# Weight-stream prefetch: a start helper, used for the first blocks, inside the fetch call and at the start of the even output projection

A Trainium2 kernel in Tile, reviewed for correctness before it was run.

## The reference

~~~python
import jax, jax.numpy as jnp
from jax import lax
import numpy as np
D_MODEL = 1024
BATCH = 1
SEQ = 1024
DEPTH = 2
EPS_RMS = 1e-6
EPS_LN = 1e-5
W_CONV = D_MODEL
CONV_K = 31
W_POOL = D_MODEL
POOL_WINDOWS = (2, 4, 8, 16)
POOL_GROUPS = len(POOL_WINDOWS)
POOL_GW = W_POOL // POOL_GROUPS
W_EVEN_IN = 3 * W_CONV + 2 * W_POOL
W_EVEN_MIX = W_CONV + W_POOL
LRU_HEADS = 12
LRU_HD = 128
W_LRU = LRU_HEADS * LRU_HD
LRU_CONV_K = 4
LRU_C = 8.0
N_EVEN = (DEPTH + 1) // 2
N_ODD = DEPTH // 2
kernel_name = "hybrid_conv_pool_rglru_trunk"
def rmsnorm(x, g):
    xf = x.astype(jnp.float32)
    y = xf * lax.rsqrt(jnp.mean(xf * xf, axis=-1, keepdims=True) + EPS_RMS)
    return (y * g.astype(jnp.float32)).astype(x.dtype)
def layernorm(x, g, b):
    xf = x.astype(jnp.float32)
    mu = jnp.mean(xf, axis=-1, keepdims=True)
    var = jnp.mean(jnp.square(xf - mu), axis=-1, keepdims=True)
    y = (xf - mu) * lax.rsqrt(var + EPS_LN)
    return (y * g.astype(jnp.float32) + b.astype(jnp.float32)).astype(x.dtype)
def causal_depthwise_conv(x, w, b):
    k = w.shape[0]
    y = lax.conv_general_dilated(
        x, w[:, None, :].astype(x.dtype), window_strides=(1,), padding=[(k - 1, 0)],
        dimension_numbers=("NWC", "WIO", "NWC"), feature_group_count=x.shape[-1])
    return y + b.astype(x.dtype)
def multiscale_pool_diff(v):
    bsz, t, _ = v.shape
    vf = v.astype(jnp.float32)
    cs_pad = jnp.pad(jnp.cumsum(vf, axis=1), ((0, 0), (1, 0), (0, 0)))
    pos = jnp.arange(1, t + 1, dtype=jnp.float32)
    outs = []
    for g, w in enumerate(POOL_WINDOWS):
        seg = cs_pad[:, :, g * POOL_GW:(g + 1) * POOL_GW]
        upper = seg[:, 1:]
        lower = jnp.pad(seg[:, :t - w + 1], ((0, 0), (w - 1, 0), (0, 0)))
        cnt = jnp.minimum(pos, jnp.float32(w))[None, :, None]
        outs.append((upper - lower) / cnt)
    return jnp.concatenate(outs, axis=-1) - vf
def even_mixer(h, w_in, conv_w, conv_b, ln_g, ln_b, pool_w, pool_b, pool_scale, w_out):
    bsz, t, _ = h.shape
    p = jnp.einsum("btd,dn->btn", h, w_in)
    a_val, a_glu, a_gate, b_val, b_gate = jnp.split(
        p, [W_CONV, 2 * W_CONV, 3 * W_CONV, 3 * W_CONV + W_POOL], axis=-1)
    u = a_val * jax.nn.sigmoid(a_glu)
    u = causal_depthwise_conv(u, conv_w, conv_b)
    u = jax.nn.silu(layernorm(u, ln_g, ln_b))
    ya = u * jax.nn.silu(a_gate)
    d = multiscale_pool_diff(b_val).reshape(bsz, t, POOL_GROUPS, POOL_GW)
    d = jnp.einsum("btgc,gce->btge", d, pool_w.astype(jnp.float32)) + pool_b.astype(jnp.float32)
    yb = (d.reshape(bsz, t, W_POOL) * pool_scale.astype(jnp.float32)).astype(h.dtype)
    yb = yb * jax.nn.silu(b_gate)
    y = jnp.concatenate([ya, yb], axis=-1)
    return jnp.einsum("btn,nd->btd", y, w_out)
def _lin_combine(c1, c2):
    a1, b1 = c1
    a2, b2 = c2
    return a1 * a2, a2 * b1 + b2
def odd_mixer(h, w_in, conv_w, conv_b, w_rg, b_rg, w_ig, b_ig, lam, w_out):
    bsz, t, _ = h.shape
    p = jnp.einsum("btd,dn->btn", h, w_in)
    xr, gate = jnp.split(p, [W_LRU], axis=-1)
    xc = causal_depthwise_conv(xr, conv_w, conv_b)
    xh = xc.reshape(bsz, t, LRU_HEADS, LRU_HD)
    r = jax.nn.sigmoid(jnp.einsum("bthi,hij->bthj", xh, w_rg).reshape(bsz, t, W_LRU).astype(jnp.float32)
                       + b_rg.astype(jnp.float32))
    i = jax.nn.sigmoid(jnp.einsum("bthi,hij->bthj", xh, w_ig).reshape(bsz, t, W_LRU).astype(jnp.float32)
                       + b_ig.astype(jnp.float32))
    log_a = -LRU_C * r * jax.nn.softplus(-lam.astype(jnp.float32))
    a = jnp.exp(log_a)
    mult = jnp.sqrt(-jnp.expm1(2.0 * log_a))
    bterm = mult * (i * xc.astype(jnp.float32))
    _, hs = lax.associative_scan(_lin_combine, (a, bterm), axis=1)
    y = hs.astype(h.dtype) * jax.nn.silu(gate)
    return jnp.einsum("btn,nd->btd", y, w_out)
def setup_inputs(seed: int = 0) -> dict:
    key = jax.random.key(seed)
    ks = iter(jax.random.split(key, 32))
    f32 = jnp.float32
    def nrm(shape, scale):
        return jax.random.normal(next(ks), shape, f32) * scale
    x = jax.random.normal(next(ks), (BATCH, SEQ, D_MODEL), f32)
    a0 = jax.random.uniform(next(ks), (N_ODD, W_LRU), f32, 0.9, 0.999)
    s = a0 ** (1.0 / LRU_C)
    lru_lambda = jnp.log(s) - jnp.log1p(-s)
    return {
        "x": x,
        "norm_even": 1.0 + nrm((N_EVEN, D_MODEL), 0.02),
        "w_in_even": nrm((N_EVEN, D_MODEL, W_EVEN_IN), D_MODEL ** -0.5),
        "conv_a_w": nrm((N_EVEN, CONV_K, W_CONV), CONV_K ** -0.5),
        "conv_a_b": nrm((N_EVEN, W_CONV), 0.01),
        "ln_a_g": 1.0 + nrm((N_EVEN, W_CONV), 0.02),
        "ln_a_b": nrm((N_EVEN, W_CONV), 0.01),
        "pool_w": nrm((N_EVEN, POOL_GROUPS, POOL_GW, POOL_GW), POOL_GW ** -0.5),
        "pool_b": nrm((N_EVEN, POOL_GROUPS, POOL_GW), 0.01),
        "pool_scale": 1.0 + nrm((N_EVEN, W_POOL), 0.1),
        "w_out_even": nrm((N_EVEN, W_EVEN_MIX, D_MODEL), W_EVEN_MIX ** -0.5),
        "norm_odd": 1.0 + nrm((N_ODD, D_MODEL), 0.02),
        "w_in_odd": nrm((N_ODD, D_MODEL, 2 * W_LRU), D_MODEL ** -0.5),
        "conv_c_w": nrm((N_ODD, LRU_CONV_K, W_LRU), LRU_CONV_K ** -0.5),
        "conv_c_b": nrm((N_ODD, W_LRU), 0.01),
        "w_rg": nrm((N_ODD, LRU_HEADS, LRU_HD, LRU_HD), LRU_HD ** -0.5),
        "b_rg": nrm((N_ODD, W_LRU), 0.01),
        "w_ig": nrm((N_ODD, LRU_HEADS, LRU_HD, LRU_HD), LRU_HD ** -0.5),
        "b_ig": nrm((N_ODD, W_LRU), 0.01),
        "lru_lambda": lru_lambda,
        "w_out_odd": nrm((N_ODD, W_LRU, D_MODEL), W_LRU ** -0.5),
        "final_norm": 1.0 + nrm((D_MODEL,), 0.02),
    }
def reference(x, norm_even, w_in_even, conv_a_w, conv_a_b, ln_a_g, ln_a_b, pool_w, pool_b,
              pool_scale, w_out_even, norm_odd, w_in_odd, conv_c_w, conv_c_b, w_rg, b_rg,
              w_ig, b_ig, lru_lambda, w_out_odd, final_norm):
    h = x
    for layer in range(DEPTH):
        if layer % 2 == 0:
            j = layer // 2
            h = h + even_mixer(rmsnorm(h, norm_even[j]), w_in_even[j], conv_a_w[j], conv_a_b[j],
                               ln_a_g[j], ln_a_b[j], pool_w[j], pool_b[j], pool_scale[j],
                               w_out_even[j])
        else:
            j = layer // 2
            h = h + odd_mixer(rmsnorm(h, norm_odd[j]), w_in_odd[j], conv_c_w[j], conv_c_b[j],
                              w_rg[j], b_rg[j], w_ig[j], b_ig[j], lru_lambda[j], w_out_odd[j])
    return rmsnorm(h, final_norm)
_drawn_inputs = setup_inputs
def setup_inputs(seed=0):
    import zlib
    import numpy as np
    out = dict(_drawn_inputs(seed))
    spreads = {}
    factors = {'norm_even': 4.422,
     'conv_a_b': 8.0,
     'ln_a_g': 8.0,
     'ln_a_b': 32.417,
     'pool_b': 8.0,
     'norm_odd': 6.427,
     'b_rg': 64.0,
     'b_ig': 51.345,
     'final_norm': 7.475,
     'conv_c_b': 8.0}
    for name, (base, spread) in spreads.items():
        noise = np.random.default_rng([zlib.crc32(name.encode()), seed]).standard_normal(out[name].shape)
        drawn = base * np.exp(spread * noise) if base else spread * noise
        out[name] = __import__('jax').numpy.asarray(drawn.astype(out[name].dtype))
    for name, factor in factors.items():
        out[name] = (out[name] * factor).astype(out[name].dtype)
    return out
~~~

## The kernel before

This version passed the check below.

~~~python
from collections import deque
from contextlib import ExitStack
import concourse.bass as bass
import concourse.tile as tile
from concourse import mybir
from concourse.masks import make_identity
from concourse._compat import with_exitstack
F32 = mybir.dt.float32
F32R = mybir.dt.float32r
AF = mybir.ActivationFunctionType
ALU = mybir.AluOpType
P = 128
T = 1024
D = 1024
H = 512
NK = D // P
NT = T // P
NL = 12
CONV_K = 31
WINS = (2, 4, 8, 16)
EPS_RMS = 1e-6
EPS_LN = 1e-5
MM_US = 0.2157
class Flow:
    def __init__(self):
        self.now = 0.0
        self.live = []
        self.back = deque()
        self.dve = None
        self.busy = False
    def spawn(self, gen):
        task = [gen, self.now]
        self.live.append(task)
        return task
    def step(self, task):
        try:
            t = next(task[0])
            task[1] = self.now if t is None else t
        except StopIteration:
            self.live = [x for x in self.live if x is not task]
    def alive(self, task):
        return any(x is task for x in self.live)
    def need(self, task):
        while self.alive(task):
            self.step(task)
    def fill(self, left=None):
        while self.back and (self.dve.clock < self.now + 0.8 if left is None else len(self.back) > left):
            self.back.popleft()()
    def tick(self):
        if self.busy:
            return
        self.busy = True
        for task in list(self.live):
            if task[1] <= self.now and self.alive(task):
                self.step(task)
        self.fill()
        self.busy = False
class Engine:
    SETS = {AF.Sigmoid: ("sigmoid",), AF.Silu: ("silu",), AF.Exp: ("exp",), AF.Sqrt: ("sqrt",),
            AF.Tanh: ("exp", "sigmoid", "silu")}
    def __init__(self, flow, eng, scalar):
        self.flow, self.eng, self.scalar = flow, eng, scalar
        self.clock = 0.0
        self.last = None
        self.table = None
    def cost(self, name, kw):
        n = 1
        for d in kw["out"].shape[1:]:
            n *= d
        if not self.scalar:
            rate = {"tensor_scalar": 0.62, "tensor_copy": 0.62, "scalar_tensor_tensor": 1.06}.get(name, 1.0)
            return 0.07 + n / 960 * rate
        sets = self.SETS.get(kw.get("func"))
        us = 0.17 + n / 1400 + 0.09 * sum(not isinstance(kw.get(x, 0.0), float) for x in ("scale", "bias"))
        if sets and self.table not in sets:
            self.table = sets[0]
            us += 1.28
        return us
    def __getattr__(self, name):
        f = getattr(self.eng, name)
        def call(**kw):
            self.clock = max(self.clock, self.flow.now) + self.cost(name, kw)
            o = kw["out"].tensor
            if o is self.last and not self.scalar:
                self.clock += 0.11
            self.last = o
            f(**kw)
            return self.clock + 0.2
        return call
@with_exitstack
def kernel_body(
    ctx: ExitStack,
    tc: tile.TileContext,
    x, norm_even, w_in_even, conv_a_w, conv_a_b, ln_a_g, ln_a_b, pool_w, pool_b, pool_scale,
    w_out_even, norm_odd, w_in_odd, conv_c_w, conv_c_b, w_rg, b_rg, w_ig, b_ig, lru_lambda,
    w_out_odd, final_norm, out,
):
    nc = tc.nc
    flow = Flow()
    act, dve = Engine(flow, nc.scalar, True), Engine(flow, nc.vector, False)
    flow.dve = dve
    spawn, need = flow.spawn, flow.need
    x, out = x[0], out[0]
    w_in_even, w_out_even, pool_w = w_in_even[0], w_out_even[0], pool_w[0]
    w_in_odd, w_out_odd = w_in_odd[0], w_out_odd[0]
    w_rg, w_ig = w_rg[0], w_ig[0]
    const = ctx.enter_context(tc.tile_pool(name="const", bufs=1))
    main = ctx.enter_context(tc.tile_pool(name="main", bufs=44))
    wpool = ctx.enter_context(tc.tile_pool(name="wpool", bufs=3))
    psum = ctx.enter_context(tc.tile_pool(name="psum", bufs=8, space=bass.MemoryType.PSUM))
    dram = ctx.enter_context(tc.tile_pool(name="dram", bufs=1, space=bass.MemoryType.DRAM))
    ctx.enter_context(tc.manual_schedule())
    def new(name, dt=F32, shape=(P, T)):
        return main.tile(list(shape), dt, tag="m", name=name)
    def bank(name):
        return psum.tile([P, H], F32, tag="ps", name=name)
    def banks(name):
        return [bank(f"{name}{q}") for q in range(2)]
    def f32(ap):
        return ap.bitcast(F32)
    def qs(q):
        return slice(q * H, (q + 1) * H)
    def blk(j):
        return slice(j * P, (j + 1) * P)
    def halves(hi, lo):
        return [(hi[:, qs(q)], lo[:, qs(q)]) for q in range(2)]
    def split(src, hi, lo, pool=False):
        yield act.copy(out=hi, in_=src)
        if pool:
            nc.gpsimd.tensor_tensor(out=lo, in0=src, in1=f32(hi), op=ALU.subtract)
            return
        yield dve.tensor_tensor(out=lo, in0=src, in1=f32(hi), op=ALU.subtract)
    def mm(ps, a, b, start, stop):
        nc.tensor.matmul(out=ps, lhsT=a, rhs=b, start=start, stop=stop)
        flow.now += MM_US * b.shape[-1] / 512
    def mm3(ps, a, b, start, stop):
        mm(ps, a[0], b[0], start, False)
        mm(ps, a[1], b[0], False, False)
        mm(ps, a[0], b[1], False, stop)
        flow.tick()
    def transpose(ps, src, idn):
        nc.tensor.transpose(out=ps, in_=src, identity=idn)
        flow.now += MM_US / 2
    def col_block(w, row, col):
        return w[row:row + D, col:col + P].rearrange("(k p) n -> p k n", p=P)
    def row_block(w, row, n, cols):
        return w[row:row + n * P, cols].rearrange("(k p) n -> p k n", p=P)
    order_a = []
    for g in range(4):
        i, j = 2 * g, 2 * g + 1
        order_a += [("glu", i), ("val", i)] + ([("bg", i - 1)] if g else [])
        order_a += [("glu", j), ("val", j), ("bv", i), ("bv", j), ("ag", g), ("bg", i), ("pool", g)]
    order_a += [("bg", NK - 1)] + [("ag", i) for i in range(4, NK)]
    order_c = [("X", 0), ("X", 1), ("X", 2), ("R", 0), ("G", 0), ("R", 1)]
    for i in range(3, NL):
        order_c += [("X", i), ("G", i - 2), ("R", i - 1)]
    order_c += [("G", NL - 2), ("R", NL - 1), ("G", NL - 1)]
    stream = []
    base = {"val": 0, "glu": D, "ag": 2 * D, "bv": 3 * D, "bg": 4 * D}
    for kind, i in order_a:
        if kind != "pool":
            stream.append((f"{kind}{i}", col_block(w_in_even, 0, base[kind] + i * P), NK, P))
    for part in ("b", "a"):
        for d in range(NK):
            stream.append((f"o{part}{d}", col_block(w_out_even, D if part == "b" else 0, d * P), NK, P))
    for kind, i in order_c:
        if kind != "R":
            stream.append((f"{kind}{i}", col_block(w_in_odd, 0, i * P + (NL * P if kind == "G" else 0)), NK, P))
    for dh in range(2):
        for k in range(0, NL, 2):
            stream.append((f"wf{dh}_{k}", row_block(w_out_odd, k * P, 2, qs(dh)), 2, H))
    w_state = {"next": 0, "loaded": 0}
    w_raw, w_view, w_task, w_started = {}, {}, {}, set()
    def cut(t, a, b):
        return t[:, :a * b].rearrange("p (a b) -> p a b", a=a)
    def w_tiles(n):
        name, src, a, b = stream[n]
        if n < len(stream) - 1:
            hl = [wpool.tile([P, T], F32R, tag=f"w_{z}", name=f"{name}_{z}") for z in ("hi", "lo")]
        else:
            hl = [new(f"{name}_{z}", F32R) for z in ("hi", "lo")]
        w_view[n] = [cut(t, a, b) for t in hl]
        return [t[:, :a * b] for t in hl]
    def w_split(n):
        name, src, a, b = stream[n]
        hi, lo = w_tiles(n)
        yield from split(w_raw.pop(n)[:, :a * b], hi, lo, True)
    def w_load(n):
        name, src, a, b = stream[n]
        hi, lo = w_tiles(n)
        nc.gpsimd.dma_start(out=w_view[n][0], in_=src)
        yield flow.now + 4.5
        yield act.activation(out=lo, in_=f32(hi), func=AF.Copy, scale=-1.0)
        nc.gpsimd.dma_start(out=w_view[n][1], in_=src, accum_op=ALU.add)
    def w_ahead(n):
        while w_state["loaded"] < min(n, 2):
            k = w_state["loaded"]
            name, src, a, b = stream[k]
            w_raw[k] = new(f"{name}_raw")
            nc.sync.dma_start(out=cut(w_raw[k], a, b), in_=src)
            w_state["loaded"] += 1
    def w_want(n):
        if n < len(stream) and n not in w_task:
            w_task[n] = spawn((w_split if n < 2 else w_load)(n))
    def w_get(name, ahead=True):
        n = w_state["next"]
        assert stream[n][0] == name, (stream[n][0], name)
        w_state["next"] += 1
        w_want(n)
        need(w_task[n])
        if ahead:
            for k in (n + 1, n + 2):
                w_want(k)
                flow.step(w_task[k]) if k in w_task and flow.alive(w_task[k]) and k not in w_started else None
                w_started.add(k)
        return w_view.pop(n)
    aux_view, aux_task = {}, {}
    def aux(name, srcs, a, b):
        raw = new(f"{name}_raw")
        m = a // len(srcs)
        for n, src in enumerate(srcs):
            nc.sync.dma_start(out=cut(raw, a, b)[:, n * m:(n + 1) * m, :], in_=src)
        yield flow.now + 4.0
        if 2 * a * b <= T:
            both = new(f"{name}_hl", F32R)
            hi, lo = both[:, :a * b], both[:, a * b:2 * a * b]
        else:
            hi, lo = new(f"{name}_hi", F32R), new(f"{name}_lo", F32R)
        aux_view[name] = [cut(t, a, b) for t in (hi, lo)]
        yield from split(raw[:, :a * b], hi[:, :a * b], lo[:, :a * b])
    def aux_want(name, srcs, a, b):
        aux_task[name] = spawn(aux(name, srcs, a, b))
    def aux_get(name):
        need(aux_task[name])
        return aux_view.pop(name)
    ident = const.tile([P, P], F32, name="ident")
    make_identity(nc, ident)
    ones_r = const.tile([P, P], F32R, name="ones_r")
    ones = new("ones", shape=(P, P))
    nc.vector.memset(ones, 1.0)
    dve.tensor_copy(out=ones_r, in_=ones)
    inv_pos = const.tile([P, 16], F32, name="inv_pos")
    for j in range(16):
        nc.gpsimd.memset(inv_pos[:, j:j + 1], 1.0 / (j + 1))
    eps_c = {}
    for n, e in enumerate((EPS_RMS, EPS_LN)):
        eps_c[e] = const.tile([P, 1], F32, name=f"eps{n}")
        nc.vector.memset(eps_c[e], e)
    V_NE, V_CB, V_LG, V_LB, V_PB, V_PS, V_NO = range(7)
    vecs = [norm_even, conv_a_b, ln_a_g, ln_a_b, pool_b.rearrange("o g c -> o (g c)"), pool_scale, norm_odd]
    U_W, U_CB, U_BR, U_BI, U_LAM = 0, 4, 5, 6, 7
    NU = 8
    vec = const.tile([P, 7 * NK], F32, name="vec")
    cw = const.tile([P, CONV_K * NK], F32, name="cw")
    vec2 = const.tile([P, NU * NL], F32, name="vec2")
    psb = const.tile([P, NK], F32, name="psb")
    sp8 = const.tile([P, 2, NL], F32, name="sp8")
    def col(v, k):
        return vec[:, v * NK + k:v * NK + k + 1]
    def col2(u, i):
        return vec2[:, u * NL + i:u * NL + i + 1]
    def rstd_small(ms, n, eps, name):
        v = const.tile([P, n], F32, name=f"{name}_v")
        r = const.tile([P, n], F32, name=f"{name}_r")
        q = const.tile([P, n], F32, name=f"{name}_q")
        act.activation(out=q, in_=ms, func=AF.Sqrt, scale=1.0 / D, bias=eps_c[eps])
        dve.tensor_scalar(out=v, in0=ms, scalar1=1.0 / D, scalar2=eps, op0=ALU.mult, op1=ALU.add)
        dve.reciprocal(out=r, in_=q)
        if n == 1:
            dve.scalar_tensor_tensor(out=q, in0=v, scalar=r, in1=r, op0=ALU.mult, op1=ALU.mult)
        else:
            dve.tensor_tensor(out=q, in0=r, in1=r, op=ALU.mult)
            dve.tensor_tensor(out=q, in0=q, in1=v, op=ALU.mult)
        dve.tensor_scalar(out=q, in0=q, scalar1=-0.5, scalar2=1.5, op0=ALU.mult, op1=ALU.add)
        dve.tensor_tensor(out=r, in0=r, in1=q, op=ALU.mult)
        return r
    hT = [halves(new(f"h{k}H", F32R), new(f"h{k}L", F32R)) for k in range(NK)]
    rows = new("rows")[:, :H].rearrange("p (s c) -> p s c", s=4)
    xs = [new(f"x{j}") for j in range(NT)]
    def load_x(j):
        nc.sync.dma_start(out=xs[j], in_=x[blk(j), :])
    def load_vec(i):
        nc.sync.dma_start(out=rows[i * NK:(i + 1) * NK, 0, :], in_=vecs[i][0].rearrange("(k p) -> k p", p=P))
    load_x(0)
    load_x(1)
    load_vec(0)
    load_x(2)
    load_x(3)
    w_ahead(1)
    load_x(4)
    load_x(5)
    w_ahead(2)
    load_x(6)
    load_x(7)
    for i in range(1, 7):
        load_vec(i)
    cwr = conv_a_w[0].rearrange("s (k p) -> (s k) p", p=P)
    nc.sync.dma_start(out=rows[:124, 1, :], in_=cwr[:124])
    nc.sync.dma_start(out=rows[:124, 2, :], in_=cwr[124:])
    nc.sync.dma_start(out=rows[:4 * NL, 3, :], in_=conv_c_w[0].rearrange("s (k p) -> (s k) p", p=P))
    for i, v in enumerate((conv_c_b, b_rg, b_ig, lru_lambda)):
        nc.sync.dma_start(out=rows[(4 + i) * NL:(5 + i) * NL, 3, :], in_=v[0].rearrange("(k p) -> k p", p=P))
    ss = const.tile([P, NT], F32, name="ss")
    def x_square(j):
        junk = new(f"junk{j}")
        act.activation(out=junk, in_=xs[j], func=AF.Square, accum_out=ss[:, j:j + 1])
    def x_scale(js):
        n, m = len(js), ss[:, js[0]:js[-1] + 1]
        v, q, r, u = [const.tile([P, n], F32, name=f"x{js[0]}_{z}") for z in "vqru"]
        act.activation(out=q, in_=m, func=AF.Sqrt, scale=1.0 / D, bias=eps_c[EPS_RMS])
        dve.tensor_scalar(out=v, in0=m, scalar1=1.0 / D, scalar2=EPS_RMS, op0=ALU.mult, op1=ALU.add)
        dve.reciprocal(out=r, in_=q)
        if n == 1:
            dve.scalar_tensor_tensor(out=u, in0=v, scalar=r, in1=r, op0=ALU.mult, op1=ALU.mult)
        else:
            dve.tensor_tensor(out=u, in0=r, in1=r, op=ALU.mult)
            dve.tensor_tensor(out=u, in0=u, in1=v, op=ALU.mult)
        dve.tensor_scalar(out=u, in0=u, scalar1=-0.5, scalar2=1.5, op0=ALU.mult, op1=ALU.add)
        for n, j in enumerate(js):
            dve.tensor_scalar(out=xs[j], in0=xs[j], scalar1=r[:, n:n + 1], scalar2=u[:, n:n + 1],
                              op0=ALU.mult, op1=ALU.mult)
    def x_turn(q, j, pks):
        for k in pks:
            transpose(pks[k][:, blk(j % 4)], xs[j][:, blk(k)], ident)
    def x_evac(q, k, ps):
        hi, lo = hT[k][q]
        act.activation(out=hi, in_=ps, func=AF.Copy, scale=col(V_NE, k))
        dve.scalar_tensor_tensor(out=lo, in0=ps, scalar=col(V_NE, k), in1=f32(hi), op0=ALU.mult,
                                 op1=ALU.subtract)
    act.activation(out=ss[:, 0:1], in_=ident[:, 0:1], func=AF.Sqrt)
    x_square(0)
    x_scale((0,))
    x_square(1)
    pv = bank("pv")
    transpose(pv[:, :NK], rows[:NK, 0, :], ident[:NK, :NK])
    act.copy(out=vec[:, :NK], in_=pv[:, :NK])
    pks = {k: bank(f"tx0{k}") for k in range(NK)}
    for j in (1, 2, 3):
        if j > 1:
            x_square(j)
        x_scale((j,))
    for j in range(4):
        x_turn(0, j, pks)
    w_want(0)
    need(w_task[0])
    for k in range(NK):
        x_evac(0, k, pks[k])
        if k == 3:
            w_want(1)
            need(w_task[1])
    x_square(4)
    wg0 = w_get("glu0", False)
    wv0 = w_get("val0", False)
    x_square(5)
    x_scale((4, 5))
    x_square(6)
    x_square(7)
    x_scale((6, 7))
    def vecs_turn():
        pv = bank("pv2")
        transpose(pv[:, 0:7 * NK], rows[:7 * NK, 0, :], ident[:7 * NK, :7 * NK])
        transpose(pv[:, P:P + 124], rows[:124, 1, :], ident[:124, :124])
        transpose(pv[:, 2 * P:2 * P + 124], rows[:124, 2, :], ident[:124, :124])
        transpose(pv[:, 3 * P:3 * P + NU * NL], rows[:NU * NL, 3, :], ident[:NU * NL, :NU * NL])
        act.copy(out=vec[:, NK:], in_=pv[:, NK:7 * NK])
        act.copy(out=cw[:, :124], in_=pv[:, P:P + 124])
        act.copy(out=cw[:, 124:], in_=pv[:, 2 * P:2 * P + 124])
        act.copy(out=vec2, in_=pv[:, 3 * P:3 * P + NU * NL])
        dve.tensor_tensor(out=psb, in0=vec[:, V_PB * NK:(V_PB + 1) * NK],
                          in1=vec[:, V_PS * NK:(V_PS + 1) * NK], op=ALU.mult)
    def proj_some(ps, w, rhs, q, ks):
        for k in ks:
            mm3(ps[q], (w[0][:, k, :], w[1][:, k, :]), rhs[k][q], k == 0, k == NK - 1)
    def proj_half(ps, w, rhs, q):
        proj_some(ps, w, rhs, q, range(NK))
    def proj(name, rhs):
        w = w_get(name)
        ps = banks(f"{name}_ps")
        for q in range(2):
            proj_half(ps, w, rhs, q)
        return ps
    gate_d = dram.tile([NK, P, T], F32, name="gate_d")
    c = [None] * NK
    yb = [None] * NK
    us = [None] * NK
    sg_glu = [None] * NK
    dd = [None] * NK
    conv_in = [0]
    def conv_op(i, s):
        def emit():
            w = cw[:, (CONV_K - 1 - s) * NK + i:(CONV_K - 1 - s) * NK + i + 1]
            dve.scalar_tensor_tensor(out=c[i][:, s:], in0=us[i][:, :T - s], scalar=w, in1=c[i][:, s:],
                                     op0=ALU.mult, op1=ALU.add)
        return emit
    lnsum = [None]
    def add_sum(i):
        if lnsum[0] is None:
            lnsum[0] = new("lnsum")
            dve.tensor_tensor(out=lnsum[0], in0=c[i - 1], in1=c[i], op=ALU.add)
        else:
            for k in (i - 1, i):
                dve.tensor_tensor(out=lnsum[0], in0=lnsum[0], in1=c[k], op=ALU.add)
    def post_glu(i, ps, qq=(0, 1)):
        if 0 in qq:
            sg_glu[i] = new(f"sg{i}")
        for q in qq:
            t = act.activation(out=sg_glu[i][:, qs(q)], in_=ps[q], func=AF.Sigmoid)
        yield t
    def post_val(i, ps):
        us[i] = new(f"u{i}")
        for q in range(2):
            t = dve.tensor_tensor(out=us[i][:, qs(q)], in0=ps[q], in1=sg_glu[i][:, qs(q)], op=ALU.mult)
        yield t
        c[i] = new(f"c{i}")
        w = cw[:, (CONV_K - 1) * NK + i:(CONV_K - 1) * NK + i + 1]
        yield act.activation(out=c[i], in_=us[i], func=AF.Identity, scale=w, bias=col(V_CB, i))
        mine = [conv_op(i, s) for s in range(1, CONV_K)]
        other = [flow.back.pop() for _ in range(min(len(flow.back), CONV_K - 1))][::-1] if i % 2 else []
        for n in range(max(len(mine), len(other))):
            flow.back.extend(other[n:n + 1] + mine[n:n + 1])
        conv_in[0] += 1
        if i % 2:
            flow.back.append(lambda: add_sum(i))
    def post_bv(i, ps, w):
        vp = new(f"vp{i}")
        for q in range(2):
            t = act.copy(out=vp[:, qs(q)], in_=ps[q])
        yield t
        cur, sh = vp, 1
        while sh < w:
            nx = new(f"dbl{i}_{sh}")
            dve.tensor_copy(out=nx[:, :sh], in_=cur[:, :sh])
            yield dve.tensor_tensor(out=nx[:, sh:], in0=cur[:, sh:], in1=cur[:, :T - sh], op=ALU.add) - 0.2
            cur, sh = nx, 2 * sh
        head = slice(0, w - 1)
        dve.tensor_tensor(out=cur[:, head], in0=cur[:, head], in1=inv_pos[:, head], op=ALU.mult)
        dve.tensor_tensor(out=cur[:, head], in0=cur[:, head], in1=vp[:, head], op=ALU.subtract)
        yield dve.scalar_tensor_tensor(out=cur[:, w - 1:], in0=cur[:, w - 1:], scalar=1.0 / w,
                                       in1=vp[:, w - 1:], op0=ALU.mult, op1=ALU.subtract)
        dh, dl = new(f"dh{i}", F32R), new(f"dl{i}", F32R)
        dd[i] = halves(dh, dl)
        yield from split(cur, dh, dl)
    def post_bg(i, ps):
        sg = new(f"sbg{i}")
        for q in range(2):
            t = act.activation(out=sg[:, qs(q)], in_=ps[q], func=AF.Silu)
        yield t
        while pool_task[i] is None or flow.alive(pool_task[i]):
            yield
        yield dve.tensor_tensor(out=yb[i], in0=yb[i], in1=sg, op=ALU.mult)
    def post_pool(i, ps):
        yb[i] = new(f"yb{i}")
        for q in range(2):
            t = act.activation(out=yb[i][:, qs(q)], in_=ps[q], func=AF.Identity, scale=col(V_PS, i),
                               bias=psb[:, i:i + 1])
        yield t
    def post_ag(i, ps):
        sg = new(f"sag{i}")
        for q in range(2):
            t = act.activation(out=sg[:, qs(q)], in_=ps[q], func=AF.Silu)
        yield t
        nc.scalar.dma_start(out=gate_d[i], in_=sg)
    def small_sum(ps, sh, sl):
        for j in range(NT):
            o = ps[:, 2 * j:2 * j + 2]
            mm(o, sh[:, blk(j)], ones_r[:, :2], True, False)
            mm(o, sl[:, blk(j)], ones_r[:, :2], False, True)
        return ps[:, :2 * NT].rearrange("p (j two) -> p j two", two=2)[:, :, 0]
    def over_part(ps, sh, sl):
        for q in range(2):
            mm(ps[q], ones_r, sh[:, qs(q)], True, False)
            mm(ps[q], ones_r, sl[:, qs(q)], False, True)
    def spread_rstd(total, eps, name, dst):
        sh, sl = new(f"{name}_sh", F32R), new(f"{name}_sl", F32R)
        yield from split(total, sh, sl)
        ps = bank(f"{name}_sum")
        ms = small_sum(ps, sh, sl)
        yield flow.now + 0.2
        r = rstd_small(ms, NT, eps, name)
        dg = new(f"{name}_dg")
        yield 0.6 + dve.tensor_tensor(out=dg.rearrange("p (j t) -> p j t", j=NT),
                                      in0=ident.unsqueeze(1).to_broadcast([P, NT, P]),
                                      in1=r.unsqueeze(2).to_broadcast([P, NT, P]), op=ALU.mult)
        dh, dl = new(f"{name}_dh", F32R), new(f"{name}_dl", F32R)
        yield from split(dg, dh, dl)
        ps = banks(f"{name}_bc")
        over_part(ps, dh, dl)
        yield flow.now + 0.2
        for q in range(2):
            t = act.copy(out=dst[:, qs(q)], in_=ps[q])
        yield t
    ya = [None] * NK
    def layer_norm():
        while conv_in[0] < NK or flow.back:
            yield
        t = dve.clock + 0.3
        ssum = lnsum[0]
        sh, sl = new("ln_sh", F32R), new("ln_sl", F32R)
        yield t
        yield from split(ssum, sh, sl)
        yield dve.clock + 0.5
        ps = banks("mean")
        over_part(ps, sh, sl)
        yield flow.now + 0.2
        mu = new("mu")
        for q in range(2):
            t = act.activation(out=mu[:, qs(q)], in_=ps[q], func=AF.Copy, scale=1.0 / D)
        yield t
        qsum = new("lnq")
        sq = {}
        for i in range(NK + 2):
            if i < NK:
                t = dve.tensor_tensor(out=c[i], in0=c[i], in1=mu, op=ALU.subtract)
            if 1 <= i <= NK:
                sq[i - 1] = qsum if i == 1 else new(f"lnsq{i - 1}")
                t2 = act.activation(out=sq[i - 1], in_=c[i - 1], func=AF.Square)
            if i >= 3:
                t = dve.tensor_tensor(out=qsum, in0=qsum, in1=sq.pop(i - 2), op=ALU.add)
            yield t - 0.2
        rstd = new("ln_rstd")
        yield from spread_rstd(qsum, EPS_LN, "ln", rstd)
        ag = {}
        hl = {}
        for i in range(NK + 4):
            if i < NK:
                ag[i] = new(f"agr{i}")
                nc.sync.dma_start(out=ag[i], in_=gate_d[i])
                t = dve.tensor_tensor(out=c[i], in0=c[i], in1=rstd, op=ALU.mult)
            if 1 <= i <= NK:
                t2 = act.activation(out=c[i - 1], in_=c[i - 1], func=AF.Silu, scale=col(V_LG, i - 1),
                                    bias=col(V_LB, i - 1))
            if 2 <= i <= NK + 1:
                t = dve.tensor_tensor(out=c[i - 2], in0=c[i - 2], in1=ag.pop(i - 2), op=ALU.mult)
            if 3 <= i <= NK + 2:
                n = i - 3
                hl[n] = new(f"yaH{n}", F32R), new(f"yaL{n}", F32R)
                t2 = act.copy(out=hl[n][0], in_=c[n])
            if i >= 4:
                n = i - 4
                t = dve.tensor_tensor(out=hl[n][1], in0=c[n], in1=f32(hl[n][0]), op=ALU.subtract)
                ya[n] = halves(*hl[n])
            yield t - 0.2
    def softplus8():
        lam = vec2[:, U_LAM * NL:(U_LAM + 1) * NL]
        la, e, s, s2, pl = [const.tile([P, NL], F32, name=f"sp_{n}") for n in range(5)]
        act.activation(out=la, in_=lam, func=AF.Abs)
        yield act.activation(out=e, in_=la, func=AF.Exp, scale=-1.0)
        dve.tensor_scalar(out=s, in0=e, scalar1=2.0, scalar2=None, op0=ALU.add)
        dve.reciprocal(out=s, in_=s)
        dve.tensor_tensor(out=s, in0=s, in1=e, op=ALU.mult)
        dve.tensor_tensor(out=s2, in0=s, in1=s, op=ALU.mult)
        dve.tensor_scalar(out=pl, in0=s2, scalar1=1.0 / 17, scalar2=1.0 / 15, op0=ALU.mult, op1=ALU.add)
        for n in (13, 11, 9, 7, 5, 3, 1):
            dve.tensor_tensor(out=pl, in0=pl, in1=s2, op=ALU.mult)
            dve.tensor_scalar(out=pl, in0=pl, scalar1=1.0 / n, scalar2=None, op0=ALU.add)
        dve.tensor_tensor(out=pl, in0=pl, in1=s, op=ALU.mult)
        dve.tensor_scalar(out=la, in0=lam, scalar1=-1.0, scalar2=0.0, op0=ALU.mult, op1=ALU.max)
        dve.tensor_scalar(out=la, in0=la, scalar1=8.0, scalar2=None, op0=ALU.mult)
        dve.tensor_scalar(out=pl, in0=pl, scalar1=16.0, scalar2=None, op0=ALU.mult)
        dve.tensor_tensor(out=sp8[:, 0, :], in0=pl, in1=la, op=ALU.add)
        yield dve.tensor_scalar(out=sp8[:, 1, :], in0=sp8[:, 0, :], scalar1=-1.0, scalar2=None, op0=ALU.mult)
    ln = spawn(layer_norm())
    bv_task, glu_task, pool_task = [None] * NK, [None] * NK, [None] * NK
    bg_task = [None] * NK
    for kind, i in order_a:
        if kind == "glu" and i == 0:
            ps, psv = banks("glu0_ps"), banks("val0_ps")
            proj_some(ps, wg0, hT, 0, range(NK))
            proj_some(psv, wv0, hT, 0, range(6))
            pks = {k: bank(f"tx1{k}") for k in range(4)}
            for j in range(4, NT):
                x_turn(1, j, pks)
            proj_some(psv, wv0, hT, 0, range(6, NK))
            for k in range(4):
                x_evac(1, k, pks[k])
            glu_task[0] = spawn(post_glu(0, ps, (0,)))
            proj_some(ps, wg0, hT, 1, range(4))
            pks = {k: bank(f"tx1{k}") for k in range(4, NK)}
            for j in range(4, NT):
                x_turn(1, j, pks)
            proj_some(psv, wv0, hT, 1, range(4))
            for k in range(4, NK):
                x_evac(1, k, pks[k])
            vecs_turn()
            proj_some(ps, wg0, hT, 1, range(4, NK))
            w_want(2)
            need(w_task[2])
            need(glu_task[0])
            glu_task[0] = spawn(post_glu(0, ps, (1,)))
            proj_some(psv, wv0, hT, 1, range(4, NK))
        elif kind == "glu":
            ps = proj(f"glu{i}", hT)
            flow.fill(CONV_K if i % 2 else 2 * CONV_K)
            glu_task[i] = spawn(post_glu(i, ps))
        elif kind == "val":
            ps = proj(f"val{i}", hT) if i else psv
            need(glu_task[i])
            spawn(post_val(i, ps))
        elif kind == "bv":
            if i % 2:
                g = i // 2
                aux_want(f"pw{g}", [pool_w[g].rearrange("(k p) e -> p k e", p=P)], 2, 256)
            bv_task[i] = spawn(post_bv(i, proj(f"bv{i}", hT), WINS[i // 2]))
        elif kind == "bg":
            bg_task[i] = spawn(post_bg(i, proj(f"bg{i}", hT)))
        elif kind == "pool":
            idx = (2 * i, 2 * i + 1)
            pwh, pwl = aux_get(f"pw{i}")
            for j in idx:
                need(bv_task[j])
            for e, j in enumerate(idx):
                ps = banks(f"pool{j}")
                for q in range(2):
                    for k in range(2):
                        mm3(ps[q], (pwh[:, k, blk(e)], pwl[:, k, blk(e)]), dd[2 * i + k][q], k == 0, k == 1)
                pool_task[j] = spawn(post_pool(j, ps))
        else:
            if i == NK - 1:
                ybs = [None] * NK
                def yb_split(k):
                    need(bg_task[k])
                    hi, lo = new(f"ybH{k}", F32R), new(f"ybL{k}", F32R)
                    ybs[k] = halves(hi, lo)
                    yield from split(yb[k], hi, lo)
                yb_task = [spawn(yb_split(k)) for k in range(3)] + [None] * (NK - 3)
            spawn(post_ag(i, proj(f"ag{i}", hT)))
    h1_d = dram.tile([T, D], F32, name="h1_d")
    part = [None] * NK
    hT2 = [None] * NK
    qs1 = [None]
    def post_ob(d, ps):
        part[d] = new(f"part{d}")
        t = dve.transpose(out=part[d], in_=xb[d])
        yield t
        for q in range(2):
            t = dve.tensor_tensor(out=part[d][:, qs(q)], in0=ps[q], in1=part[d][:, qs(q)], op=ALU.add)
        yield t
    def post_h1(d, ps):
        need(ob_task[d])
        raw = part[d]
        g = col(V_NO, d)
        hT2[d] = halves(new(f"k{d}H", F32R), new(f"k{d}L", F32R))
        for q in range(2):
            t = dve.tensor_tensor(out=raw[:, qs(q)], in0=ps[q], in1=raw[:, qs(q)], op=ALU.add)
        yield t - 0.6
        for q in range(2):
            t = act.activation(out=hT2[d][q][0], in_=raw[:, qs(q)], func=AF.Copy, scale=g)
        yield t - 0.6
        for q in range(2):
            dve.scalar_tensor_tensor(out=hT2[d][q][1], in0=raw[:, qs(q)], scalar=g,
                                     in1=f32(hT2[d][q][0]), op0=ALU.mult, op1=ALU.subtract)
        sq = new("h1q" if d == 0 else f"h1sq{d}")
        t = act.activation(out=sq, in_=raw, func=AF.Square)
        if d == 0:
            qs1[0] = sq
        else:
            yield t
            t = dve.tensor_tensor(out=qs1[0], in0=qs1[0], in1=sq, op=ALU.add)
        if d == NK - 1:
            spawn(norm_odd_gen())
        yield t
        hn = new(f"h1n{d}")
        yield dve.transpose(out=hn, in_=raw)
        for a in range(4):
            nc.sync.dma_start(
                out=h1_d[:, d * P + a * 32:d * P + (a + 1) * 32].rearrange("(b j) i -> j b i", j=32),
                in_=hn[a * 32:(a + 1) * 32, :].rearrange("j (b i) -> j b i", i=32))
    bc = [None, False]
    def norm_odd_gen():
        bc[0] = new("rstd1")
        yield from spread_rstd(qs1[0], EPS_RMS, "h1", bc[0])
        bc[1] = True
    xb = [None] * NK
    def x_block(d):
        if d < NK:
            xb[d] = new(f"xb{d}")
            for a in range(4):
                nc.sync.dma_start(
                    out=xb[d][a * 32:(a + 1) * 32, :].rearrange("j (b i) -> j b i", i=32),
                    in_=x[:, d * P + a * 32:d * P + (a + 1) * 32].rearrange("(b j) i -> j b i", j=32))
    ob_task = [None] * NK
    x_block(0)
    for d in range(NK):
        w = w_get(f"ob{d}", d > 0)
        ps = banks(f"ob{d}_ps")
        if d == 0:
            for k in range(NK):
                if yb_task[k] is None:
                    yb_task[k] = spawn(yb_split(k))
                need(yb_task[k])
            w_want(w_state["next"])
            for k in range(NK):
                for q in range(2):
                    mm3(ps[q], (w[0][:, k, :], w[1][:, k, :]), ybs[k][q], k == 0, k == NK - 1)
        else:
            for q in range(2):
                proj_half(ps, w, ybs, q)
        x_block(d + 1)
        ob_task[d] = spawn(post_ob(d, ps))
        if d == NK - 3:
            spawn(softplus8())
    h1_task = [None] * NK
    for d in range(NK):
        w = w_get(f"oa{d}")
        ps = banks(f"oa{d}_ps")
        if d == 0:
            for k in range(NK):
                while ya[k] is None:
                    flow.step(ln)
                for q in range(2):
                    mm3(ps[q], (w[0][:, k, :], w[1][:, k, :]), ya[k][q], k == 0, k == NK - 1)
        else:
            for q in range(2):
                proj_half(ps, w, ya, q)
        h1_task[d] = spawn(post_h1(d, ps))
    hT = hT2
    hs = [None] * NL
    xc = [None] * NL
    xcs = [None] * NL
    rgw = [None] * NL
    def post_x(i, ps):
        while not bc[1]:
            yield
        xr = new(f"xr{i}")
        for q in range(2):
            t = dve.tensor_tensor(out=xr[:, qs(q)], in0=ps[q], in1=bc[0][:, qs(q)], op=ALU.mult)
        yield t
        xc[i] = new(f"xc{i}")
        yield act.activation(out=xc[i], in_=xr, func=AF.Identity, scale=col2(U_W + 3, i), bias=col2(U_CB, i))
        for s in range(1, 4):
            t = dve.scalar_tensor_tensor(out=xc[i][:, s:], in0=xr[:, :T - s], scalar=col2(U_W + 3 - s, i),
                                         in1=xc[i][:, s:], op0=ALU.mult, op1=ALU.add)
            yield t - (0.2 if s < 3 else 0)
        xh, xl = new(f"xch{i}", F32R), new(f"xcl{i}", F32R)
        xcs[i] = halves(xh, xl)
        yield from split(xc[i], xh, xl)
    def post_r(i, pss):
        gates = []
        for h in range(2):
            gt = new(f"ri{i}{h}")
            for q in range(2):
                t = act.activation(out=gt[:, qs(q)], in_=pss[h][q], func=AF.Sigmoid, bias=col2(U_BR + h, i))
            gates.append(gt)
        r, ig = gates
        yield t
        t = dve.tensor_tensor(out=xc[i], in0=ig, in1=xc[i], op=ALU.mult)
        yield t
        a, m = ig, new(f"m{i}")
        act.activation(out=a, in_=r, func=AF.Exp, scale=sp8[:, 1, i:i + 1])
        act.activation(out=r, in_=r, func=AF.Tanh, scale=sp8[:, 0, i:i + 1])
        yield act.activation(out=m, in_=a, func=AF.Square)
        yield dve.scalar_tensor_tensor(out=m, in0=m, scalar=1.0, in1=r, op0=ALU.add, op1=ALU.mult)
        yield act.activation(out=m, in_=m, func=AF.Sqrt)
        dve.tensor_tensor(out=m, in0=m, in1=xc[i], op=ALU.mult)
        hs[i] = new(f"hs{i}")
        yield dve.tensor_tensor_scan(out=hs[i], data0=a, data1=m, initial=0.0, op0=ALU.mult, op1=ALU.add)
    def post_g(i, ps):
        gt = new(f"gt{i}")
        for q in range(2):
            t = dve.tensor_tensor(out=gt[:, qs(q)], in0=ps[q], in1=bc[0][:, qs(q)], op=ALU.mult)
        yield t
        yield act.activation(out=gt, in_=gt, func=AF.Silu)
        while flow.alive(r_task[i]):
            yield
        yield dve.tensor_tensor(out=hs[i], in0=hs[i], in1=gt, op=ALU.mult)
    x_task, r_task, g_task = [None] * NL, [None] * NL, [None] * NL
    fv, f_task = [None] * NL, [None] * NL
    def f_split(k):
        need(g_task[k])
        hi, lo = new(f"fh{k}", F32R), new(f"fl{k}", F32R)
        fv[k] = halves(hi, lo)
        yield from split(hs[k], hi, lo)
    def f_want(k):
        if k < NL and f_task[k] is None:
            f_task[k] = spawn(f_split(k))
    for kind, i in order_c:
        if kind == "X":
            if i % 2 == 0:
                aux_want(f"rg{i}", [w[i:i + 2].rearrange("a p n -> p a n") for w in (w_rg, w_ig)], 4, P)
            if i == 0:
                w = w_get("X0")
                ps = banks("X0_ps")
                for k in range(NK):
                    if k == NK - 1:
                        while hT2[k] is None:
                            flow.step(h1_task[k])
                    for q in range(2):
                        mm3(ps[q], (w[0][:, k, :], w[1][:, k, :]), hT[k][q], k == 0, k == NK - 1)
            else:
                ps = proj(f"X{i}", hT)
            x_task[i] = spawn(post_x(i, ps))
        elif kind == "R":
            if i % 2 == 0:
                hi, lo = aux_get(f"rg{i}")
                for a in range(2):
                    rgw[i + a] = [(hi[:, 2 * h + a, :], lo[:, 2 * h + a, :]) for h in range(2)]
            while not bc[1]:
                flow.now += 0.2
                flow.tick()
            need(x_task[i])
            rps = []
            for h in range(2):
                ps = banks(f"ri{i}{h}_ps")
                for q in range(2):
                    mm3(ps[q], rgw[i][h], xcs[i][q], True, True)
                rps.append(ps)
            r_task[i] = spawn(post_r(i, rps))
        else:
            if i == NL - 1:
                f_want(0)
                f_want(1)
            g_task[i] = spawn(post_g(i, proj(f"G{i}", hT)))
    ss2 = const.tile([P, 2, NT], F32, name="ss2")
    h2 = [None] * 4
    def post_half0(pr, ps, h1n):
        h2[pr] = new(f"h2_{pr}")
        for q in range(2):
            t = dve.tensor_tensor(out=h2[pr][:, qs(q)], in0=ps[q], in1=h1n[:, q, :], op=ALU.add)
        yield t
        for jj in range(2):
            junk = new(f"junkf{pr}{jj}", shape=(P, H))
            t = act.activation(out=junk, in_=h2[pr][:, qs(jj)], func=AF.Square,
                               accum_out=ss2[:, 0, 2 * pr + jj:2 * pr + jj + 1])
        yield t
        for q in range(2):
            t = dve.tensor_tensor(out=h2[pr][:, qs(q)], in0=h2[pr][:, qs(q)], in1=fn[:, :H], op=ALU.mult)
        js = slice(2 * pr, 2 * pr + 2)
        yield dve.tensor_scalar(out=ss2[:, 0, js], in0=ss2[:, 0, js], scalar1=1.0 / D, scalar2=EPS_RMS,
                                op0=ALU.mult, op1=ALU.add)
    hb = [None] * NT
    chained, half1_task = [False] * NT, [None] * NT
    fq = const.tile([P, NT], F32, name="fq")
    def post_half1(j, ps, h1n):
        hb[j] = new(f"hb{j}", shape=(P, H))
        yield dve.tensor_tensor(out=hb[j], in0=ps, in1=h1n, op=ALU.add)
        o = new(f"o{j}")
        act.activation(out=o[:, H:], in_=hb[j], func=AF.Square, accum_out=ss2[:, 1, j:j + 1])
        t = act.activation(out=fq[:, j:j + 1], in_=ss2[:, 1, j:j + 1], func=AF.Sqrt, scale=1.0 / D,
                           bias=ss2[:, 0, j:j + 1])
        v, r, u = [const.tile([P, 1], F32, name=f"fin{j}_{z}") for z in "vru"]
        act.activation(out=v, in_=ss2[:, 1, j:j + 1], func=AF.Identity, scale=1.0 / D, bias=ss2[:, 0, j:j + 1])
        yield t + 0.1
        dve.reciprocal(out=r, in_=fq[:, j:j + 1])
        dve.scalar_tensor_tensor(out=u, in0=v, scalar=r, in1=r, op0=ALU.mult, op1=ALU.mult)
        dve.tensor_scalar(out=u, in0=u, scalar1=-0.5, scalar2=1.5, op0=ALU.mult, op1=ALU.add)
        dve.tensor_tensor(out=r, in0=r, in1=u, op=ALU.mult)
        chained[j] = True
        yield float("inf")
        dve.scalar_tensor_tensor(out=o[:, H:], in0=hb[j], scalar=r, in1=fn[:, H:], op0=ALU.mult, op1=ALU.mult)
        nc.sync.dma_start(out=out[blk(j), H:], in_=o[:, H:])
        act.activation(out=o[:, :H], in_=h2[j // 2][:, qs(j % 2)], func=AF.Copy, scale=r)
        nc.sync.dma_start(out=out[blk(j), :H], in_=o[:, :H])
    fn = new("fn")
    nc.sync.dma_start(out=fn, in_=final_norm.rearrange("(o d) -> o d", o=1).to_broadcast([P, D]))
    for dh in range(2):
        tail = 2 if dh == 0 else 4
        pss = [bank(f"f{dh}{j}") for j in range(NT)]
        wv = {}
        def go(k, j):
            yh, yl = fv[k][j // 4]
            s = blk(j % 4)
            mm3(pss[j], (yh[:, s], yl[:, s]), wv[k], k == 0, k == NL - 1)
        for k in range(NL):
            f_want(k)
            need(f_task[k])
            if k % 2 == 0:
                hi, lo = w_get(f"wf{dh}_{k}")
                wv[k], wv[k + 1] = [(hi[:, kk, :], lo[:, kk, :]) for kk in range(2)]
            for n in range(k + 1, k + (3 if k < NL - tail - 2 else 5)):
                f_want(n)
            if k == 6:
                h1n = [new(f"h1n{dh}{pr}", shape=(P, 2, H)) for pr in range(4)]
                for pr in range(4):
                    nc.sync.dma_start(out=h1n[pr], in_=row_block(h1_d, 2 * pr * P, 2, qs(dh)))
            if k < NL - tail:
                for j in range(NT):
                    go(k, j)
        for j in range(NT):
            for k in range(NL - tail, NL):
                go(k, j)
            if dh == 0 and j % 2 == 1:
                spawn(post_half0(j // 2, pss[j - 1:j + 1], h1n[j // 2]))
            elif dh == 1:
                if j:
                    while not chained[j - 1]:
                        flow.step(half1_task[j - 1])
                half1_task[j] = spawn(post_half1(j, pss[j], h1n[j // 2][:, j % 2, :]))
                flow.step(half1_task[j])
                if j:
                    need(half1_task[j - 1])
    need(half1_task[NT - 1])
    while flow.live:
        flow.now += 0.1
        flow.tick()
_INS = ['x', 'norm_even', 'w_in_even', 'conv_a_w', 'conv_a_b', 'ln_a_g', 'ln_a_b', 'pool_w', 'pool_b',
        'pool_scale', 'w_out_even', 'norm_odd', 'w_in_odd', 'conv_c_w', 'conv_c_b', 'w_rg', 'b_rg',
        'w_ig', 'b_ig', 'lru_lambda', 'w_out_odd', 'final_norm']
_OUTS = [((1, 1024, 1024), 'float32')]
def kernel(**inputs):
    import numpy as _np
    import concourse.bacc as _bacc
    import concourse.tile as _tile
    from concourse import mybir as _mybir
    from concourse.bass_utils import run_bass_kernel_spmd as _run
    nc = _bacc.Bacc("TRN2", target_bir_lowering=False, num_devices=1)
    arrays, args = {}, []
    for name in _INS:
        a = _np.ascontiguousarray(inputs[name])
        arrays[f"in_{name}_dram"] = a
        args.append(nc.dram_tensor(f"in_{name}_dram", a.shape, _mybir.dt.from_np(a.dtype), kind="ExternalInput").ap())
    for i, (shape, dtype) in enumerate(_OUTS):
        dt = _mybir.dt.from_np(_np.dtype(dtype))
        args.append(nc.dram_tensor(f"out_{i}_dram", shape, dt, kind="ExternalOutput").ap())
    with _tile.TileContext(nc) as tc:
        kernel_body(tc, *args)
    r = _run(nc, [arrays], core_ids=[0])
    got = tuple(r.results[0][f"out_{i}_dram"] for i in range(len(_OUTS)))
    return got[0]
~~~

## The change

The change replaces the `w_started` bookkeeping with one helper, `w_start`, which spawns a weight load and steps it once so that its first DMA is issued at once. `w_get` uses it for its two-block lookahead. It is also called right after `glu0` and `val0` are fetched, so that `glu1` and `val1` are already loading during the first projections, and at `ob0`, so that `ob2` loads under the long first output projection. The aim is to hide weight DMA latency behind matmuls that are already queued.

~~~diff
--- before.py
+++ after.py
@@ -169,9 +169,9 @@
     for dh in range(2):
         for k in range(0, NL, 2):
             stream.append((f"wf{dh}_{k}", row_block(w_out_odd, k * P, 2, qs(dh)), 2, H))
     w_state = {"next": 0, "loaded": 0}
-    w_raw, w_view, w_task, w_started = {}, {}, {}, set()
+    w_raw, w_view, w_task = {}, {}, {}
     def cut(t, a, b):
         return t[:, :a * b].rearrange("p (a b) -> p a b", a=a)
     def w_tiles(n):
         name, src, a, b = stream[n]
@@ -201,19 +201,21 @@
             w_state["loaded"] += 1
     def w_want(n):
         if n < len(stream) and n not in w_task:
             w_task[n] = spawn((w_split if n < 2 else w_load)(n))
+    def w_start(*ns):
+        for n in ns:
+            if n < len(stream) and n not in w_task:
+                w_want(n)
+                flow.step(w_task[n])
     def w_get(name, ahead=True):
         n = w_state["next"]
         assert stream[n][0] == name, (stream[n][0], name)
         w_state["next"] += 1
         w_want(n)
         need(w_task[n])
         if ahead:
-            for k in (n + 1, n + 2):
-                w_want(k)
-                flow.step(w_task[k]) if k in w_task and flow.alive(w_task[k]) and k not in w_started else None
-                w_started.add(k)
+            w_start(n + 1, n + 2)
         return w_view.pop(n)
     aux_view, aux_task = {}, {}
     def aux(name, srcs, a, b):
         raw = new(f"{name}_raw")
@@ -350,8 +352,9 @@
             need(w_task[1])
     x_square(4)
     wg0 = w_get("glu0", False)
     wv0 = w_get("val0", False)
+    w_start(2, 3)
     x_square(5)
     x_scale((4, 5))
     x_square(6)
     x_square(7)
@@ -582,9 +585,8 @@
             for k in range(4, NK):
                 x_evac(1, k, pks[k])
             vecs_turn()
             proj_some(ps, wg0, hT, 1, range(4, NK))
-            w_want(2)
             need(w_task[2])
             need(glu_task[0])
             glu_task[0] = spawn(post_glu(0, ps, (1,)))
             proj_some(psv, wv0, hT, 1, range(4, NK))
@@ -687,9 +689,9 @@
             for k in range(NK):
                 if yb_task[k] is None:
                     yb_task[k] = spawn(yb_split(k))
                 need(yb_task[k])
-            w_want(w_state["next"])
+            w_start(w_state["next"], w_state["next"] + 1)
             for k in range(NK):
                 for q in range(2):
                     mm3(ps[q], (w[0][:, k, :], w[1][:, k, :]), ybs[k][q], k == 0, k == NK - 1)
         else:
~~~

## The check

The check is the build for the chip, then a run in the instruction-level simulator with its race detector on. The run must end, and the outputs must be finite and agree with the reference within bounds. The ways it can end:

A. it passes
B. a data race: two accesses to the same memory (SBUF, PSUM or DRAM) that nothing orders, a PSUM bank conflict among them
C. a semaphore race: a wait that different increments can meet, or an increment or clear that is not ordered with a wait and can change what the wait sees
D. deadlock or hang: instructions wait on each other for ever, whether the build finds the cycle, the simulator stops, or the run times out
E. NaN or inf turns up in an output or on the way
F. wrong values: finite, but they differ from the reference by more than the check allows
G. a read of memory that was never written or still holds another tile's data, or an access out of bounds
H. the build refuses the kernel: no space, an operand or instruction that the hardware rules do not allow, or a check of the builder such as low-precision accumulation
I. the chip stops the program with an error

## The review, before the run

**Weight slots at the new early call (least trusted).** `wpool` has `bufs=3`, and the tags `w_hi` and `w_lo` each have three slots. Every block but the last allocates there through `w_tiles`, including blocks 0 and 1, which reach it from `w_split`.

When `w_start(2, 3)` runs, `wg0` (block 0) and `wv0` (block 1) have been fetched but none of their matmuls has been emitted. Stepping block 2 takes the third slot. Stepping block 3 runs `nc.gpsimd.dma_start(out=w_view[n][0], in_=src)` into a fourth tile, which must wait for a release.

The earliest possible release is block 0, after `proj_some(ps, wg0, hT, 1, range(4, NK))`. Blocks 1 and 2 are used later still.

**Can that wait be met?** A Pool DMA waiting for later PE work would not by itself be a cycle, so the second step of task 3 decides.
- `flow.now` at the call is 33 transposes × 0.10785 = 3.56. Both loads yield 3.56 + 4.5 = 8.06.
- Each `mm3` adds 0.647. After the seventh `mm3` of `proj_some(ps, wg0, hT, 0, range(NK))`, `now` is 8.09.
- That tick steps tasks 2 and 3. Each emits `act.activation(out=lo, in_=f32(hi), func=AF.Copy, scale=-1.0)` on ScalarE.
- The `x_evac(1, k, ...)` calls come afterwards, and their `act.activation(out=hi, ...)` follows on the same engine.

The Trainium skill's page "PSUM — Partial Sum Buffer" says the ScalarE queue is strict FIFO. The kernel also runs under `tc.manual_schedule()`, so emission order should be engine order.

The cycle is:
1. ScalarE's negation for block 3 waits for block 3's hi DMA.
2. That DMA waits for block 0's slot.
3. Block 0's slot waits for the second-half `wg0` matmuls.
4. Those matmuls read `hT[k][1]`, written by `x_evac(1, k)`.
5. `x_evac(1, k)` sits behind the negation on ScalarE.

No other slot frees earlier. The first-half matmuls do not release block 0, because the second half reads the same tile.

**Previous order.** Block 2 was started only after the last `wg0` matmul had been emitted. Blocks 3 and 4 were started inside `w_get("glu1")`, when both `wg0` and `wv0` were finished in program order. At most three blocks were live.

**`w_get` lookahead.** At block n, live tiles are n, n+1 and n+2, and block n-1's matmuls are already emitted. Three slots suffice. Skipping tasks already in `w_task` is equivalent here, since every such task has been stepped.

**`ob0`.** `w_get("ag7")` already started `ob0` and `ob1`. The new call adds only `ob2`, so three blocks are live, with `ag7`'s uses emitted. Safe.

**Final weights.** `wf0_10` is held past its loop with `wf1_0` and `wf1_2`: three live. `wf1_10` goes to the main pool. Safe and unchanged.

**Pool queue.** Block 2's accumulating DMA is queued behind block 3's blocked load, so `glu1` would be late in any case. The split itself (`lo = -hi`, then add `src`) is unchanged. Both DMAs belong on GpSimd, since the skill's page "DMA: Bandwidth & Descriptors" gives casting and accumulating DMAs to that queue.

**Races, PSUM, numerics, reads.** No PSUM allocation, shape, dtype or formula changes. Every `w_view` entry is filled before it is popped, because `need(w_task[n])` precedes the pop. Dependencies on tiles are still tracked by the framework. Nothing new can give NaN, a wrong value or a stale read.

**Remaining doubt.** If the scheduler could move the ready `x_evac` ahead of the blocked negation, the kernel would pass, but a manual schedule should not reorder one engine's stream. The shortage could also be reported as lack of space, although all the tiles fit in their pools.

A 5%, B 1%, C 1%, D 88%, E 0.5%, F 1%, G 1%, H 2%, I 0.5%.

Forecast: D.

## The result

The version deadlocked.

~~~text
DeadlockException: Deadlock detected!
Tile val1_hi_279 (needed by I-281, InstDMACopy from kernel.py::191) is waiting for a slot of tag 'w_hi' of pool 'wpool' (bufs=3); all of that tag's slots are held by glu0_hi_250, glu1_hi_276, val0_hi_262.
If the tiles on a line above must be live at the same time, raise bufs= for their tag or give some of them another tag.
  line 916, in kernel: with _tile.TileContext(nc) as tc:
~~~

## The repair

A later version passed the same check. Against the failing version:

~~~diff
--- before.py
+++ after.py
@@ -353,7 +353,7 @@
     x_square(4)
     wg0 = w_get("glu0", False)
     wv0 = w_get("val0", False)
-    w_start(2, 3)
+    w_start(2)
     x_square(5)
     x_scale((4, 5))
     x_square(6)
~~~

## Why

**Which tile is which.** The stream begins with `glu0`, `val0`, `glu1`, `val1`, which are blocks 0 to 3. The tool's waiter `val1_hi_279` is therefore block 3, and the three holders are blocks 0, 1 and 2. `wpool` is opened with `bufs=3`, so the tag `w_hi` has exactly three slots.

**Code order.**
1. The splits of blocks 0 and 1 write `glu0_hi` and `val0_hi`.
2. `wg0` and `wv0` are fetched, but no matmul on them has been emitted yet.
3. `w_start(2, 3)` spawns and steps block 2. Its load `nc.gpsimd.dma_start(out=w_view[n][0], in_=src)` is the first write of `glu1_hi` and takes the third slot.
4. The same call steps block 3, whose load is the first write of `val1_hi`. This is the waiting `InstDMACopy`.
5. Only later come the holders' last readers. For `glu0_hi` these are the matmuls of `proj_some(ps, wg0, hT, 1, range(4, NK))`. The last readers of `val0_hi` and `glu1_hi` come later still.

So the waiter stands in code before every event that could free a slot.

**Why the wait never ends.** The second-half `wg0` matmuls read `hT[k][1]`, which `x_evac(1, k, ...)` writes with its ScalarE copy and the VectorE subtraction that reads it. Before those copies are emitted, block 3's second step issues `act.activation(out=lo, in_=f32(hi), func=AF.Copy, scale=-1.0)` on ScalarE. By `flow.now` this falls in the seventh `mm3` of the first `wg0` projection: 3.56 + 4.5 = 8.06, and 3.56 + 7 × 0.647 = 8.09.

Under `tc.manual_schedule()` that negation should stay ahead of `x_evac(1, k, ...)`. It needs the blocked DMA's data. Its output `val1_lo` is also the fourth `w_lo` tile and would need a slot of that tag. The circle is: block 3's load, block 0's release, the second-half `wg0` matmuls, `x_evac(1, k, ...)`, block 3's negation, block 3's load.

**The repair.** `w_start(2, 3)` becomes `w_start(2)`, and nothing else changes. Three blocks are then live. `val1` is first started by the lookahead in `w_get("glu1")`, after the last matmuls on `wg0` and `wv0` have been emitted, so its slot comes from a release earlier in the code. This is a cure: the fourth simultaneous tile is gone, while `glu1` still starts early.

The `w_start` helper, the dropped `w_started` set, the dropped `w_want(2)` and the extra start at `ob0` all remain in the passing version. None of them caused the fault.

**Raising `bufs`.** The tool suggests this, but it looks tight. `main` takes 44 × 4 KiB = 176 KiB per partition, and four slots of two tags would take 32 KiB. That makes 208 KiB, about all that the Trainium skill's page "SBUF — State Buffer" calls usable, before `const` gets anything. Not run.

**Not settled.** The message names the waiter and the holders, not the whole circle. The ScalarE link is read from the code. Whether a scheduler free to reorder would have escaped was not run, nor was any gain in speed from the prefetch.

## On a chip

The build stops with the exception, so no program reaches a chip. A program with the same orders as waits would hang, since each link of the circle waits on the next; this rests on the code's order of emission, and nothing shown ran it.

## The review in hindsight

The review was right, on the tile and on the letter. The deciding step was counting live blocks at the new call against `bufs=3`, in "Stepping block 3 runs `nc.gpsimd.dma_start(out=w_view[n][0], in_=src)` into a fourth tile, which must wait for a release."

It did not stop there. It granted that a Pool DMA waiting for later PE work "would not by itself be a cycle", and then found the return path through ScalarE by working out at which `mm3` the negation is emitted. The tool's three holders are the blocks it listed.

One small omission: it followed the circle only through the `hi` data. The negation's own output is also the fourth `w_lo` tile, so the ScalarE instruction would have been stuck on a slot as well.

## What to carry to other kernels

When a prefetch is moved earlier, count the tiles of its tag that are live at the new call, including those fetched whose readers have not yet been emitted, and compare with `bufs`. Where the count exceeds it, find the holder's last reader and trace what that reader needs back through each in-order engine queue. If an instruction that waits on the blocked load sits in such a queue ahead of what the reader needs, the wait closes on itself. Starting one block fewer can keep part of the prefetch, as `w_start(2)` did here.
